# A change to a kernel

A Trainium2 kernel in Tile for eight cores. Each change is traced through the code before it is run; then its result is given, and at the end why.

## The inputs

From the reference program:

~~~python
D_MODEL = 2048
BATCH = 1
SEQ = 256
DEPTH = 2
N_A = DEPTH // 2
N_B = DEPTH - N_A
A_HEADS = 16
Q_LORA = 512
KV_LORA = 512
NOPE_DIM = 128
ROPE_DIM = 64
V_DIM = 128
ROPE_THETA = 10000.0
B_HEADS = 16
B_HEAD_DIM = 128
D_FF = 4 * D_MODEL
Q_BLOCK = 128
NORM_EPS = 1e-6
kernel_name = "yoco_mla_stickbreaking_trunk"
_drawn_inputs = setup_float32
def setup_float32(seed: int = 0) -> dict:
    key = jax.random.key(0)
    ks = jax.random.split(key, 24)
    f32 = jnp.float32
    def w(k, shape, fan_in):
        return jax.random.normal(k, shape, f32) * (fan_in ** -0.5)
    def gain(k, shape):
        return 1.0 + 0.05 * jax.random.normal(k, shape, f32)
    return {
        "x": jax.random.normal(ks[0], (BATCH, SEQ, D_MODEL), f32),
        "a_pre_g": gain(ks[1], (N_A, D_MODEL)),
        "a_post_g": gain(ks[2], (N_A, D_MODEL)),
        "a_w_dq_dkv": w(ks[3], (N_A, D_MODEL, Q_LORA + KV_LORA + ROPE_DIM), D_MODEL),
        "a_q_norm_g": gain(ks[4], (N_A, Q_LORA)),
        "a_kv_norm_g": gain(ks[5], (N_A, KV_LORA)),
        "a_w_uq": w(ks[6], (N_A, Q_LORA, A_HEADS * (NOPE_DIM + ROPE_DIM)), Q_LORA),
        "a_w_ukv": w(ks[7], (N_A, KV_LORA, A_HEADS * (NOPE_DIM + V_DIM)), KV_LORA),
        "a_w_o": w(ks[8], (N_A, A_HEADS * V_DIM, D_MODEL), A_HEADS * V_DIM),
        "kv_norm_g": gain(ks[9], (D_MODEL,)),
        "w_kv_shared": w(ks[10], (D_MODEL, 2 * B_HEADS * B_HEAD_DIM), D_MODEL),
        "b_pre_g": gain(ks[11], (N_B, D_MODEL)),
        "b_post_g": gain(ks[12], (N_B, D_MODEL)),
        "b_w_q": w(ks[13], (N_B, D_MODEL, B_HEADS * B_HEAD_DIM), D_MODEL),
        "b_w_o": w(ks[14], (N_B, B_HEADS * B_HEAD_DIM, D_MODEL), B_HEADS * B_HEAD_DIM),
        "mlp_pre_g": gain(ks[15], (DEPTH, D_MODEL)),
        "mlp_post_g": gain(ks[16], (DEPTH, D_MODEL)),
        "mlp_w_up": w(ks[17], (DEPTH, D_MODEL, D_FF), D_MODEL),
        "mlp_w_down": w(ks[18], (DEPTH, D_FF, D_MODEL), D_FF),
    }
def setup_float32(seed=0):
    import zlib
    import numpy as np
    out = dict(_drawn_inputs(seed))
    spreads = {}
    factors = {'b_pre_g': 6.251}
    for name, (base, spread) in spreads.items():
        noise = np.random.default_rng([zlib.crc32(name.encode()), seed]).standard_normal(out[name].shape)
        drawn = base * np.exp(spread * noise) if base else spread * noise
        out[name] = __import__('jax').numpy.asarray(drawn.astype(out[name].dtype))
    for name, factor in factors.items():
        out[name] = (out[name] * factor).astype(out[name].dtype)
    return out
def setup_inputs():
    return {k: jnp.asarray(v).astype(jnp.bfloat16) for k, v in setup_float32(0).items()}
~~~

## The kernel

This version passes the check below.

~~~python
import numpy as np
import ml_dtypes
import concourse.bass as bass
import concourse.tile as tile
from concourse import mybir
BF = mybir.dt.bfloat16
F32 = mybir.dt.float32
ACT = mybir.ActivationFunctionType
ALU = mybir.AluOpType
AX = mybir.AxisListType
ALL8 = ("core_a", "core_b", "hbm")
EPS = 1e-6
D = 2048
NC_ = 16
NEG = -1.0e30
def input_shard_spec():
    return {
        "a_w_uq": (None, None, ALL8),
        "a_w_ukv": (None, None, ALL8),
        "a_w_o": (None, ALL8, None),
        "b_w_q": (None, None, ALL8),
        "b_w_o": (None, ALL8, None),
        "mlp_w_up": (None, None, ALL8),
        "mlp_w_down": (None, ALL8, None),
    }
def _tables():
    p = np.arange(128)
    ident = np.eye(128, dtype=np.float32)
    ones = np.ones((128, 128), np.float32)
    causal_kq = np.where(p[:, None] > p[None, :], NEG, 0.0)
    causal_qk = np.where(p[None, :] > p[:, None], NEG, 0.0)
    strict_kq = np.where(p[:, None] >= p[None, :], NEG, 0.0)
    sel = (p[:, None] % 16 == np.arange(16)[None, :]).astype(np.float32)
    own = (p[:, None] // 8 == np.arange(16)[None, :]).astype(np.float32)
    tb = np.concatenate([ident, ones, causal_kq, causal_qk, strict_kq, sel, own], axis=1).astype(ml_dtypes.bfloat16)
    pos = np.arange(256, dtype=np.float32)
    inv = (10000.0 ** (-np.arange(0, 64, 2, dtype=np.float32) / 64)).astype(np.float32)
    ang = (pos[:, None] * inv[None, :]).astype(np.float32)
    c, s = np.cos(ang).T, np.sin(ang).T
    cos = np.concatenate([c, c, c, c], axis=0)
    sin = np.concatenate([-s, s, -s, s], axis=0)
    suffix = np.where(p[:, None] > p[None, :], -1.0, 0.0)
    return tb, np.concatenate([cos, sin, suffix], axis=1).astype(np.float32)
class _Pinned:
    def __init__(self, tc, eng):
        self.tc, self.eng, self.last, self.on = tc, eng, None, False
    def __getattr__(self, name):
        f = getattr(self.eng, name)
        def call(*a, **k):
            i = f(*a, **k)
            if self.on and self.last is not None:
                self.tc.add_manual_dep(i.ins, self.last.ins.name,
                                       mybir.DependencyInfo(mybir.DependencyClass.NoSync, mybir.DependencyReason.DATA),
                                       reason="issue order")
            if hasattr(i, "ins"):
                self.last = i
            return i
        return call
def kernel(tc, ins, outs):
    nc = tc.nc
    ins = {k: v[:] for k, v in ins.items()}
    out = outs[0][0]
    V, A, T, P, SY = _Pinned(tc, nc.vector), _Pinned(tc, nc.scalar), nc.tensor, nc.gpsimd, nc.sync
    def pinned(fn, *a):
        V.on = A.on = True
        r = fn(*a)
        V.on = A.on = False
        return r
    tb_np, tf_np = _tables()
    tb_d = nc.inline_tensor(tb_np, name="tbl_b")
    tf_d = nc.inline_tensor(tf_np, name="tbl_f")
    pid = SY.partition_id()
    import contextlib
    es = contextlib.ExitStack()
    with es:
        cst = es.enter_context(tc.sbuf_pool(name="cst", bufs=1))
        wk = es.enter_context(tc.sbuf_pool(name="wk", bufs=2))
        wp = es.enter_context(tc.sbuf_pool(name="wp", bufs=8))
        ea_es = contextlib.ExitStack()
        ea = ea_es.enter_context(tc.sbuf_pool(name="ea", bufs=1))
        pb = es.enter_context(tc.psum_pool(name="pb", bufs=6))
        py = es.enter_context(tc.psum_pool(name="py", bufs=1))
        def ps(dt=F32, cols=512):
            return pb.tile([128, cols], dt, tag="big", name="psb")
        def w_(shape, dt, tag, bufs=None):
            return wk.tile(shape, dt, tag=tag, name=tag, **({"bufs": bufs} if bufs else {}))
        A.preload_act_table_set("natural_log_exp_and_others")
        recent = []
        win = [3]
        def ld(dst, src):
            i = SY.dma_start(out=dst, in_=src)
            window = win[0]
            if len(recent) >= window:
                tc.add_manual_dep(i.ins, recent[-window].ins.name,
                                  mybir.DependencyInfo(mybir.DependencyClass.Sync, mybir.DependencyReason.DATA),
                                  reason="load window")
            recent.append(i)
        def ldw(dst, src, n):
            m = dst.shape[1] // n
            for i in range(n):
                ld(dst[:, m * i:m * i + m], src[:, m * i:m * i + m])
        rows = lambda ap: ap.rearrange("(c p) -> c p", p=128)
        kpf = lambda ap: ap.rearrange("(c p) f -> p c f", p=128)
        x2 = ins["x"][0]
        dq = ins["a_w_dq_dkv"][0]
        tb = cst.tile([128, tb_np.shape[1]], BF, name="tb")
        ident, ones, m_kq, m_qk, m_st, sel, own = (
            tb[:, 0:128], tb[:, 128:256], tb[:, 256:384], tb[:, 384:512], tb[:, 512:640], tb[:, 640:656], tb[:, 656:672])
        g0r = ea.tile([24, 128], BF, name="g0r")
        g1r = ea.tile([128, 128], BF, name="g1r")
        A.dma_start(out=tb[:], in_=tb_d[:, :])
        A.dma_start(out=g0r[0:16, :], in_=rows(ins["a_pre_g"].flatten()))
        tf = cst.tile([128, 640], F32, name="tf")
        cosT, sinT, sufF = tf[:, 0:256], tf[:, 256:512], tf[:, 512:640]
        cf = cst.tile([128, 3, 128], F32, name="cf")
        nonesF, onesF, identF = cf[:, 0, :], cf[:, 1, :], cf[:, 2, :]
        jk = ea.tile([128, 128], BF, name="jk")
        P.memset(jk[:], 0.25)
        P.memset(nonesF, -1.0)
        P.memset(onesF, 1.0)
        xt = [ea.tile([128, D], BF, name=f"x{h}") for h in range(2)]
        wdq = ea.tile([128, 16, 128], BF, name="wdq")
        for k in range(2):
            ld(xt[0][:, 1024 * k:1024 * k + 1024], x2[0:128, 1024 * k:1024 * k + 1024])
        dqc = kpf(dq[:, bass.ds(pid * 128, 128)])
        ldw(wdq[:], dqc, 2)
        wuq = ea.tile([128, 4, 384], BF, name="wuq")
        ld(wuq[:], kpf(ins["a_w_uq"][0]))
        wkr = ea.tile([128, 16, 64], BF, name="wkr")
        ldw(wkr[:], kpf(dq[:, 1024:1088]), 2)
        ld(tf[:, 0:512], tf_d[:, 0:512])
        wukv = ea.tile([128, 4, 2, 256], BF, name="wukv")
        ldw(wukv[:].rearrange("p c h f -> p c (h f)"), kpf(ins["a_w_ukv"][0]), 2)
        for k in range(2):
            ld(xt[1][:, 1024 * k:1024 * k + 1024], x2[128:256, 1024 * k:1024 * k + 1024])
        A.dma_start(out=g0r[16:20, :], in_=rows(ins["a_q_norm_g"].flatten()))
        A.dma_start(out=g0r[20:24, :], in_=rows(ins["a_kv_norm_g"].flatten()))
        P.dma_start(out=g1r[0:16, :], in_=rows(ins["a_post_g"].flatten()))
        P.dma_start(out=g1r[16:48, :], in_=rows(ins["mlp_pre_g"].flatten()))
        P.dma_start(out=g1r[48:80, :], in_=rows(ins["mlp_post_g"].flatten()))
        P.dma_start(out=g1r[80:96, :], in_=rows(ins["kv_norm_g"].flatten()))
        P.dma_start(out=g1r[96:112, :], in_=rows(ins["b_pre_g"].flatten()))
        P.dma_start(out=g1r[112:128, :], in_=rows(ins["b_post_g"].flatten()))
        xo = ea.tile([32, D], BF, name="xo")
        for h in range(2):
            ld(xo[16 * h:16 * h + 16, :], x2[bass.ds(pid * 16 + 128 * h, 16), :])
        wo = [None, None]
        def load_wo(i, pool):
            wo[i] = pool.tile([128, 2, D], BF, name=f"wo{i}")
            src = (ins["a_w_o"] if i == 0 else ins["b_w_o"])[0]
            for j in range(2):
                for k in range(2):
                    ld(wo[i][:, k, 1024 * j:1024 * j + 1024], src[128 * k:128 * k + 128, 1024 * j:1024 * j + 1024])
        load_wo(0, ea)
        ld(sufF, tf_d[:, 512:640])
        up, dn = [[], []], [[], []]
        def load_mlp(l, extra=(), mid=None):
            extra = list(extra)
            for i in range(4):
                t = extra.pop(0) if extra else wp.tile([128, 4096], BF, tag="mw", name=f"up{l}{i}")
                tv = t[:].rearrange("p (c f) -> p c f", c=16)
                ldw(tv, kpf(ins["mlp_w_up"][l][:, 256 * i:256 * i + 256]), 4)
                up[l].append(tv)
            if mid:
                mid()
            for i in range(4):
                t = extra.pop(0) if extra else wp.tile([128, 4096], BF, tag="mw", name=f"dn{l}{i}")
                dn[l].append(t[:].rearrange("p (k f) -> p k f", k=2))
            for j in range(2):
                for i in range(4):
                    src = ins["mlp_w_down"][l][256 * i:256 * i + 256, :].rearrange("(k p) f -> p k f", p=128)
                    for k in range(2):
                        ld(dn[l][i][:, k, 1024 * j:1024 * j + 1024], src[:, k, 1024 * j:1024 * j + 1024])
        load_mlp(0, mid=lambda: win.__setitem__(0, 4))
        lat = [cst.tile([128, 8, 128], BF, name=f"lat{h}") for h in range(2)]
        rsb = [[cst.tile([128, 1024], BF, name=f"rs{h}{j}") for j in range(2)] for h in range(2)]
        agb = [cst.tile([128, 8, 256], BF, name=f"ag{h}") for h in range(2)]
        sgb = [cst.tile([128, 8, 16], F32, name=f"sg{h}") for h in range(2)]
        fin = agb
        hres = [cst.tile([128, 16, 16], F32, name=f"h{h}") for h in range(2)]
        hgn = [cst.tile([128, 16, 16], F32, name=f"hg{h}") for h in range(2)]
        epsc = cst.tile([128, 1], F32, name="epsc")
        V.memset(epsc[:], EPS)
        kr = cst.tile([128, 2, 256], BF, name="kr")
        V.memset(kr[:], 0.0)
        g = cst.tile([128, 152], F32, name="g")
        gg = cst.tile([128, 4, 16], F32, name="gg")
        xT = [ea.tile([128, 16, 128], BF, name=f"xT{h}") for h in range(2)]
        evx = [ea.tile([128, 128], F32, name=f"evx{h}") for h in range(2)]
        rx = [ea.tile([128, 128], F32, name=f"rx{h}") for h in range(2)]
        wqr = ea.tile([128, 4, 2, 64], BF, name="wqr")
        wqx = ea.tile([128, 4, 2, 64], BF, name="wqx")
        qT = cst.tile([128, 2, 256], BF, name="qT")
        qr = cst.tile([128, 256], BF, name="qr")
        kT = cst.tile([128, 2, 256], BF, name="kT")
        vt = [cst.tile([128, 2, 128], BF, name=f"v{h}") for h in range(2)]
        oT = [cst.tile([128, 2, 128], BF, name=f"oT{h}") for h in range(2)]
        ev2 = [cst.tile([128, 16], F32, name=f"ev2{h}") for h in range(2)]
        hid = [cst.tile([128, 8, 128], BF, name=f"hid{h}") for h in range(2)]
        shared = [t[:] for t in lat + rsb[0] + rsb[1] + agb + sgb]
        cc = es.enter_context(tc.collective(replica_groups=[list(range(8))], shared_outs=shared, sems=34))
        slot = iter(cc.sems)
        def send(dst, src, **pat):
            s = next(slot)
            inc = cc.remote_dma_broadcast_einops(dst, src, remote_sem=s, **pat)
            cc.wait_inc(s, inc, acquire=[dst])
        es.enter_context(tc.manual_schedule(engines={mybir.EngineType.PE}))
        gv = lambda i: g[:, 16 * i:16 * i + 16]
        g_apost, g_mpre, g_mpost, g_kvn, g_bpre, g_bpost, g_apre = (
            gv(0), [gv(1), gv(2)], [gv(3), gv(4)], gv(5), gv(6), gv(7), gv(8))
        g_q, g_kv = g[:, 144:148], g[:, 148:152]
        def bct(ap, n=16):
            return ap.unsqueeze(2).to_broadcast([128, ap.shape[1], n])
        def b1(ap, n=2):
            return ap.unsqueeze(1).to_broadcast([128, n, ap.shape[1]])
        def rstd(dst, src, scale, shape, bias=None):
            ln = w_(shape, F32, "ln")
            A.activation(ln[:], src, ACT.Ln, scale=scale, bias=bias[:] if bias is not None else 0.0)
            A.activation(dst, ln[:], ACT.Exp, scale=-0.5)
        ab = lambda ap, a=2: ap.rearrange("p (a b) -> p a b", a=a)
        fl = lambda ap: ap.rearrange("p a b -> p (a b)")
        def e_(shape, dt, tag):
            return ea.tile(shape, dt, tag=tag, name=tag)
        def spin(n):
            pj = py.tile([128, 16, 16], F32, tag="y", name="pyt")
            for _ in range(n):
                T.matmul(pj[:, 0:8, :].rearrange("p a b -> p (a b)"), lhsT=jk[:], rhs=jk[:], start=True, stop=True)
        def gains0():
            pg = ps(BF, 32)
            T.transpose(pg[:, 0:24], g0r[:], ident[0:24, 0:24])
            V.tensor_copy(g[:, 128:144], pg[:, 0:16])
            V.tensor_copy(g[:, 144:152], pg[:, 16:24])
        def gains1():
            pg = ps(BF, 128)
            T.transpose(pg[:], g1r[:], ident)
            V.tensor_copy(g[:, 0:128], pg[:])
            V.tensor_tensor(gg[:, 0, :], g_apost, g_mpre[0], ALU.mult)
            V.tensor_tensor(gg[:, 1, :], g_bpost, g_mpre[1], ALU.mult)
        def x_tr(h):
            for b in range(4):
                p_ = ps(BF, 512)
                for i in range(4):
                    T.transpose(p_[:, 128 * i:128 * i + 128], xt[h][:, 128 * (4 * b + i):128 * (4 * b + i) + 128], ident)
                if b == 3 or h == 0:
                    V.tensor_tensor(xT[h][:, 4 * b:4 * b + 4, :], ab(p_[:], 4), bct(g_apre[:, 4 * b:4 * b + 4], 128), ALU.mult)
                else:
                    for i in range(4):
                        A.activation(xT[h][:, 4 * b + i, :], p_[:, 128 * i:128 * i + 128], ACT.Copy,
                                     scale=g_apre[:, 4 * b + i:4 * b + i + 1])
        lsi = [None, None]
        def latent(h):
            pl = ps()
            for c in range(16):
                T.matmul(pl[:, 0:128], lhsT=wdq[:, c, :], rhs=xT[h][:, c, :], start=c == 0, stop=c == 15)
            ls = w_([128, 128], BF, "ls")
            lsi[h] = V.tensor_copy(ls[:], pl[:, 0:128])
            send(lat[h][:], ls[:], repeat="R p f -> S p R f")
        vxs = [None, None]
        def vx_sq(h):
            vx = w_([128, 2], F32, "vx")
            vxs[h] = vx
            o = agb[h][:].rearrange("p r f -> p (r f)")
            for k in range(2):
                cs = slice(1024 * k, 1024 * k + 1024)
                A.activation(o[:, cs], xt[h][:, cs], ACT.Square, accum_out=vx[:, k:k + 1])
                yield
        def vx_fin(h):
            vx = w_([128, 1], F32, "vxm")
            V.tensor_tensor(vx[:], vxs[h][:, 0:1], vxs[h][:, 1:2], ALU.add)
            V.tensor_scalar(vx[:], vx[:], 1.0 / D, EPS, ALU.mult, ALU.add)
            dg = e_([128, 128], F32, "dg")
            V.tensor_scalar(dg[:], identF, vx[:], None, ALU.mult)
            pv = ps()
            T.matmul(pv[:, 0:128], lhsT=onesF, rhs=dg[:], start=True, stop=True)
            V.tensor_scalar(evx[h][:], pv[:, 0:128], EPS, None, ALU.mult)
            rstd(rx[h][:], pv[:, 0:128], 1.0, [128, 128])
        def krope(h):
            tk = slice(128 * h, 128 * h + 128)
            pk = ps()
            for c in range(16):
                T.matmul(pk[0:64, 0:128], lhsT=wkr[:, c, :], rhs=xT[h][:, c, :], start=c == 0, stop=c == 15)
            yield
            kw = e_([64, 2, 128], F32, "kw")
            V.last, V.on = lgi[h], True
            V.tensor_tensor(kw[:, 0, :], pk[0:64, 0:128], rx[h][0:64, :], ALU.mult)
            V.on = False
            V.tensor_copy(kw[0:32, 1, :], kw[32:64, 0, :])
            V.tensor_copy(kw[32:64, 1, :], kw[0:32, 0, :])
            V.tensor_tensor(kw[:, 0, :], kw[:, 0, :], cosT[0:64, tk], ALU.mult)
            V.tensor_tensor(kw[:, 1, :], kw[:, 1, :], sinT[0:64, tk], ALU.mult)
            V.tensor_tensor(kr[0:64, 0, tk], kw[:, 0, :], kw[:, 1, :], ALU.add)
            V.tensor_copy(kr[64:128, 1, tk], kr[0:64, 0, tk])
            yield
        def prep_uq():
            V.last, V.on = lsi[0], True
            w4 = wuq[:].rearrange("p c (h f) -> p c h f", h=2)
            V.tensor_copy(wqr[:], w4[:, :, :, 128:192])
            V.on = False
            V.tensor_copy(wqx[:, :, :, 0:32], w4[:, :, :, 160:192])
            V.tensor_copy(wqx[:, :, :, 32:64], w4[:, :, :, 128:160])
        def prep_xo():
            po = ps(BF, 512)
            for c in range(16):
                T.transpose(po[:, 32 * c:32 * c + 32], xo[:, 128 * c:128 * c + 128], ident[0:32, 0:32])
            pv = po[:].rearrange("p (c h t) -> p c h t", c=16, h=2)
            for h in range(2):
                V.tensor_copy(hres[h][:], pv[:, :, h, :])
                V.tensor_tensor(hgn[h][:], hres[h][:], bct(g_mpre[0]), ALU.mult)
        lgi = [None, None]
        def qkv_a(h):
            tk = slice(128 * h, 128 * h + 128)
            lg = e_([128, 8, 128], BF, f"lg{h}")
            V.on = A.on = h == 1
            lgi[h] = V.tensor_tensor(lg[:, 0:4, :], lat[h][:, 0:4, :], bct(g_q, 128), ALU.mult)
            sq = e_([128, 8, 128], BF, f"sql{h}")
            A.activation(sq[:], lat[h][:], ACT.Square)
            V.on = A.on = False
            P.tensor_tensor(lg[:, 4:8, :], lat[h][:, 4:8, :], bct(g_kv, 128), ALU.mult)
            pq = ps()
            for j in range(2):
                for c in range(4):
                    T.matmul(pq[:, 128 * j:128 * j + 128], lhsT=wuq[:, c, 192 * j:192 * j + 128], rhs=lg[:, c, :], start=c == 0, stop=c == 3)
            pst = ps()
            for j in range(2):
                for c in range(4):
                    T.matmul(pst[:, 128 * j:128 * j + 128], lhsT=ones, rhs=sq[:, 4 * j + c, :], start=c == 0, stop=c == 3)
            for j, w in enumerate((wqr, wqx)):
                for c in range(4):
                    T.matmul(pq[:, 256 + 128 * j:384 + 128 * j], lhsT=fl(w[:, c, :, :]), rhs=lg[:, c, :], start=c == 0, stop=c == 3)
            ms = e_([128, 2, 128], F32, "ms")
            V.scalar_tensor_tensor(ms[:], ab(pst[:, 0:256]), 1.0 / 512, b1(evx[h][:]), ALU.mult, ALU.add)
            s = e_([128, 2, 128], F32, f"s2{h}")
            ln = e_([128, 2, 128], F32, "lns")
            A.activation(ln[:], ms[:], ACT.Ln)
            A.activation(s[:], ln[:], ACT.Exp, scale=-0.5)
            yield
            pk = ps()
            for j in range(2):
                for c in range(4):
                    T.matmul(pk[:, 128 * j:128 * j + 128], lhsT=wukv[:, c, j, 0:128], rhs=lg[:, 4 + c, :], start=c == 0, stop=c == 3)
            cs = e_([128, 2, 128], F32, "csq")
            P.tensor_tensor(cs[:, 0, :], cosT[:, tk], s[:, 0, :], ALU.mult)
            P.tensor_tensor(cs[:, 1, :], sinT[:, tk], s[:, 0, :], ALU.mult)
            V.on = h == 1
            V.tensor_tensor(qT[:, :, tk], ab(pq[:, 0:256]), s[:, 0:1, :].to_broadcast([128, 2, 128]), ALU.mult)
            V.on = False
            V.tensor_tensor(cs[:], cs[:], ab(pq[:, 256:512]), ALU.mult)
            V.tensor_tensor(qr[:, tk], cs[:, 0, :], cs[:, 1, :], ALU.add)
            V.tensor_tensor(kT[:, :, tk], ab(pk[:, 0:256]), s[:, 1:2, :].to_broadcast([128, 2, 128]), ALU.mult)
            pv = ps()
            for c in range(4):
                T.matmul(pv[:, 0:256], lhsT=lg[:, 4 + c, :], rhs=wukv[:, c, :, 128:256], start=c == 0, stop=c == 3)
            pc = py.tile([128, 16], F32, tag="st", name="pst")
            T.matmul(pc[:, 0:1], lhsT=s[0:1, 1, :], rhs=onesF[0:1, 0:1], start=True, stop=True)
            yield
            col = w_([128, 1], F32, "col")
            A.activation(col[:], pc[:, 0:1], ACT.Copy)
            A.activation(fl(vt[h][:]), pv[:, 0:256], ACT.Copy, scale=col[:])
        def attn_a(h):
            tk = slice(128 * h, 128 * h + 128)
            nk = h + 1
            pS, pT = ps(), ps()
            for j in range(2):
                o = pS[:, 256 * j:256 * j + 128 * nk]
                T.matmul(o, lhsT=qT[:, j, tk], rhs=kT[:, j, 0:128 * nk], start=True, stop=False)
                T.matmul(o, lhsT=qr[:, tk], rhs=kr[:, j, 0:128 * nk], start=False, stop=False)
                T.matmul(pS[:, 256 * j + 128 * h:256 * j + 128 * h + 128], lhsT=ident, rhs=m_qk, start=False, stop=True)
            nm = w_([128, 2], F32, "nm")
            V.tensor_reduce(nm[:], ab(pS[:])[:, :, 0:128 * nk], AX.X, ALU.max, negate=True)
            dm = w_([128, 2, 128], BF, "dm")
            for j in range(2):
                V.tensor_scalar(dm[:, j, :], ident, nm[:, j:j + 1], None, ALU.mult)
            yield
            for kb in range(nk):
                ks = slice(128 * kb, 128 * kb + 128)
                for j in range(2):
                    o = pT[:, 256 * kb + 128 * j:256 * kb + 128 * j + 128]
                    T.matmul(o, lhsT=kT[:, j, ks], rhs=qT[:, j, tk], start=True, stop=False)
                    T.matmul(o, lhsT=kr[:, j, ks], rhs=qr[:, tk], start=False, stop=False)
                    if kb == h:
                        T.matmul(o, lhsT=ident, rhs=m_kq, start=False, stop=False)
                    T.matmul(o, lhsT=ones, rhs=dm[:, j, :], start=False, stop=True)
            pt = w_([128, 512], BF, "pt")
            A.activation(pt[:, 0:256 * nk], pT[:, 0:256 * nk], ACT.Exp, scale=192.0 ** -0.5)
            yield
            po = ps()
            for kb in range(nk):
                T.matmul(po[:, 256:512], lhsT=ones, rhs=pt[:, 256 * kb:256 * kb + 256], start=kb == 0, stop=kb == nk - 1)
            for j in range(2):
                for kb in range(nk):
                    T.matmul(po[:, 128 * j:128 * j + 128], lhsT=vt[kb][:, j, :],
                             rhs=pt[:, 256 * kb + 128 * j:256 * kb + 128 * j + 128], start=kb == 0, stop=kb == nk - 1)
            rs = w_([128, 256], F32, "rsum", 1)
            ln = w_([128, 256], F32, "lsum", 1)
            A.activation(ln[:], po[:, 256:512], ACT.Ln)
            A.activation(rs[:], ln[:], ACT.Exp, scale=-1.0)
            V.tensor_tensor(fl(oT[h][:]), po[:, 0:256], rs[:], ALU.mult)
        def evac_send(h, prods):
            for j in range(2):
                sb = w_([128, 1024], BF, "send", 4)
                pp = [ps(), ps()]
                yield from prods[j](pp)
                A.activation(sb[:, 0:512], pp[0][:], ACT.Copy)
                V.tensor_copy(sb[:, 512:1024], pp[1][:])
                send(rsb[h][j][:], sb[:], rearrange="R (S t) f -> S (R t) f", sizes={"t": 16})
                yield
        def evac_send4(h, prods):
            for j in range(2):
                sb = w_([128, 1024], BF, "send", 4)
                pp = [ps(), ps()]
                gen = prods[j](pp, True)
                for gi in range(2):
                    o = 512 * gi
                    for _ in range(2):
                        next(gen, None)
                    A.activation(sb[:, o:o + 512], pp[gi][:], ACT.Copy)
                    send(rsb[h][j][:, o:o + 512], sb[:, o:o + 512], rearrange="R (S t) f -> S (R t) f", sizes={"t": 16})
                    yield
        def wo_(i, h):
            def mk(pi):
                def mm(pp):
                    for gi in range(2):
                        c0 = 1024 * pi + 512 * gi
                        for j in range(2):
                            T.matmul(pp[gi][:], lhsT=oT[h][:, j, :], rhs=wo[i][:, j, c0:c0 + 512], start=j == 0, stop=j == 1)
                    return iter(())
                return mm
            return evac_send(h, [mk(pi) for pi in range(2)])
        def stat_mm(sq):
            pst = py.tile([128, 16], F32, tag="st", name="pst")
            for c in range(16):
                T.matmul(pst[:], lhsT=ones, rhs=sq[:, c, :], start=c == 0, stop=c == 15)
            return pst
        def post(h, gcrit, gpost, gnext2, mlp, mode):
            pyt = py.tile([128, 16, 16], F32, tag="y", name="pyt")
            sq = w_([128, 16, 16], BF, "sq")
            t1 = w_([128, 16, 16], F32, "t1")
            pst = py.tile([128, 16], F32, tag="st", name="pst")
            def part_sum(j):
                for c in range(8 * j, 8 * j + 8):
                    T.matmul(pst[:], lhsT=ones, rhs=sq[:, c, :], start=c == 0, stop=c == 15)
            for j in range(2):
                cs = slice(8 * j, 8 * j + 8)
                for c in range(8 * j, 8 * j + 8):
                    T.matmul(pyt[:, c, :], lhsT=rsb[h][j][:, 128 * (c % 8):128 * (c % 8) + 128], rhs=sel, start=True, stop=True)
                if j == 1:
                    part_sum(0)
                A.activation(sq[:, cs, :], pyt[:, cs, :], ACT.Square)
                V.tensor_tensor(t1[:, cs, :], pyt[:, cs, :], bct(gcrit[:, cs]), ALU.mult)
                yield
            part_sum(1)
            r = w_([128, 16], F32, "r")
            if mlp:
                ms = w_([128, 16], F32, "msp")
                V.scalar_tensor_tensor(ms[:], pst[:], 1.0 / D, ev2[h][:], ALU.mult, ALU.add)
                rstd(r[:], ms[:], 1.0, [128, 16])
            else:
                rstd(r[:], pst[:], 1.0 / D, [128, 16], epsc)
            rb = b1(r[:], 16)
            V.tensor_tensor(t1[:], t1[:], rb, ALU.mult)
            hb = w_([128, 256], BF, "hb")
            hb3 = hb[:].rearrange("p (c t) -> p c t", c=16)
            V.tensor_tensor(hb3, t1[:], hgn[h][:] if mode == "mlp" else hres[h][:], ALU.add)
            send(agb[h][:], hb[:], repeat="R p f -> S p R f")
            if mode == "mlp":
                t2 = w_([128, 16, 16], F32, "t2")
                V.on = True
                V.tensor_tensor(t2[:], pyt[:], bct(gpost), ALU.mult)
                V.tensor_tensor(t2[:], t2[:], rb, ALU.mult)
                V.tensor_tensor(hres[h][:], t2[:], hres[h][:], ALU.add)
                V.on = False
            else:
                V.tensor_tensor(hres[h][:], t1[:], hres[h][:], ALU.add)
            sq2 = w_([128, 16, 16], BF, "sq")
            A.activation(sq2[:], hres[h][:], ACT.Square)
            yield
            pst2 = stat_mm(sq2)
            if mode == "mlp":
                v = w_([128, 16], F32, "v")
                V.tensor_scalar(v[:], pst2[:], 1.0 / D, EPS, ALU.mult, ALU.add)
                V.scalar_tensor_tensor(ev2[h][:], v[:], EPS, v[:], ALU.mult, ALU.mult)
            else:
                sr = w_([128, 16], F32, "sr")
                rstd(sr[:], pst2[:], 1.0 / D, [128, 16], epsc)
                send(sgb[h][:], sr[:], repeat="R p f -> S p R f")
                V.tensor_tensor(hgn[h][:], hres[h][:], bct(gnext2), ALU.mult)
        hTs, evc = [None, None], [None, None]
        def fin_prep(h):
            hp = hgn[h][:].rearrange("p a b -> p (a b)")
            V.tensor_copy(hp.rearrange("p (e t c) -> p c e t", e=2, c=8), hres[h][:].rearrange("p (c e) t -> p c e t", e=2))
            yield
            pf = ps(F32, 256)
            for e in range(2):
                T.matmul(pf[:, 128 * e:128 * e + 128], lhsT=hp[:, 128 * e:128 * e + 128], rhs=identF, start=True, stop=True)
            hTs[h] = w_([128, 256], F32, "hT")
            V.tensor_copy(hTs[h][:], pf[:])
            evc[h] = w_([128, 1], F32, "evc")
            tmp = w_([128, 16], F32, "v")
            V.scalar_tensor_tensor(tmp[:], ev2[h][:], 1.0, own, ALU.mult, ALU.mult, accum_out=evc[h][:])
        def fin_(h, g_, splits):
            pyt = py.tile([128, 16, 16], F32, tag="y", name="pyt")
            pst = py.tile([128, 16], F32, tag="st", name="pst")
            sq = w_([128, 16, 16], BF, "sq")
            t1 = w_([128, 256], F32, "t1")
            t1v = t1[:].rearrange("p (e t c) -> p c e t", e=2, c=8)
            c0 = 0
            for c1 in splits:
                for c in range(c0, c1):
                    T.matmul(pyt[:, c, :], lhsT=rsb[h][c // 8][:, 128 * (c % 8):128 * (c % 8) + 128], rhs=sel, start=True, stop=True)
                A.activation(sq[:, c0:c1, :], pyt[:, c0:c1, :], ACT.Square)
                V.tensor_tensor(t1v[:, c0 // 2:c1 // 2], pyt[:, c0:c1, :].rearrange("p (c e) t -> p c e t", e=2),
                                bct(g_[:, c0:c1]).rearrange("p (c e) t -> p c e t", e=2), ALU.mult)
                yield
                for c in range(c0, c1):
                    T.matmul(pst[:], lhsT=ones, rhs=sq[:, c, :], start=c == 0, stop=c == 15)
                c0 = c1
            pf = ps(F32, 256)
            for e in range(2):
                T.matmul(pf[:, 128 * e:128 * e + 128], lhsT=t1[:, 128 * e:128 * e + 128], rhs=identF, start=True, stop=True)
            tmp = w_([128, 16], F32, "v")
            vc = w_([128, 1], F32, "vc")
            V.scalar_tensor_tensor(tmp[:], pst[:], 1.0 / D, own, ALU.mult, ALU.mult, accum_out=vc[:])
            lc, rc = w_([128, 1], F32, "lc"), w_([128, 1], F32, "rc")
            A.activation(lc[:], vc[:], ACT.Ln, bias=evc[h][:])
            A.activation(rc[:], lc[:], ACT.Exp, scale=-0.5)
            fs = w_([128, 256], BF, "fs")
            V.scalar_tensor_tensor(fs[:], pf[:], rc[:], hTs[h][:], ALU.mult, ALU.add)
            dst = out[128 * h:128 * h + 128, :].rearrange("(r t) (c f) -> (t c) r f", t=16, f=256)
            n = 64 if h == 0 else 32
            for k in range(128 // n):
                q = slice(n * k, n * k + n)
                send(fin[h][q], fs[q, :], repeat="R p f -> S p R f")
                (SY if k % 2 == 0 else A).dma_start(out=dst[q], in_=fin[h][q])
        def hsrc(h, c):
            return agb[h][:].rearrange("p r (c t) -> p r c t", c=16)[:, :, c, :]
        def r8(ap):
            return ap.rearrange("p (r t) -> p r t", r=8)
        def up_(l, h):
            for q in range(2):
                p_ = ps()
                for j in range(4):
                    n = 4 * q + j
                    for c in range(16):
                        T.matmul(r8(p_[:, 128 * j:128 * j + 128]),
                                 lhsT=up[l][n // 2][:, c, 128 * (n % 2):128 * (n % 2) + 128], rhs=hsrc(h, c),
                                 start=c == 0, stop=c == 15)
                        if c == 7:
                            yield
                    if j == 3:
                        rl = w_([128, 512], F32, "rl")
                        A.activation(rl[:], p_[:], ACT.Relu)
                        V.tensor_tensor(fl(hid[h][:, 4 * q:4 * q + 4, :]), rl[:], p_[:], ALU.mult)
                    yield
        def down_(l, h, last=False):
            def mk(pi):
                def mm(pp, by_group=False):
                    order = [(0, 0), (1, 0), (0, 1), (1, 1)] if pi == 0 and not by_group else [(0, 0), (0, 1), (1, 0), (1, 1)]
                    for n, (gi, kh) in enumerate(order):
                        c0 = 1024 * pi + 512 * gi
                        for k in range(4 * kh, 4 * kh + 4):
                            T.matmul(pp[gi][:], lhsT=hid[h][:, k, :], rhs=dn[l][k // 2][:, k % 2, c0:c0 + 512],
                                     start=k == 0, stop=k == 7)
                        if n < 3 or by_group:
                            yield
                return mm
            return (evac_send4 if last else evac_send)(h, [mk(pi) for pi in range(2)])
        def prep_b():
            for c in range(16):
                V.on = A.on = True
                V.tensor_scalar(wq[:, c, :], wq[:, c, :], g_bpre[:, c:c + 1], 128.0 ** -0.5, ALU.mult, ALU.mult)
                V.tensor_scalar(wkv[:, c, :, :], wkv[:, c, :, :], g_kvn[:, c:c + 1], None, ALU.mult)
                V.on = A.on = False
                yield
        def qkv_b(h):
            tk = slice(128 * h, 128 * h + 128)
            sb = b1(sgb[h][:].rearrange("p r t -> p (r t)"))
            p1 = ps()
            specs = [(0, wq, None, 0), (1, wq, None, 1), (2, wkv, 0, 0), (3, wkv, 0, 1), (0, wkv, 1, 0), (1, wkv, 1, 1)]
            for n, (i, w, sec, hd) in enumerate(specs):
                if n == 4:
                    p2 = ps()
                p_ = p1 if n < 4 else p2
                for c in range(16):
                    l = w[:, c, 128 * hd:128 * hd + 128] if sec is None else w[:, c, sec, 128 * hd:128 * hd + 128]
                    T.matmul(r8(p_[:, 128 * i:128 * i + 128]), lhsT=l, rhs=hsrc(h, c), start=c == 0, stop=c == 15)
                    if c == 7:
                        yield
                if n == 3:
                    V.tensor_tensor(qT[:, :, tk], ab(p1[:, 0:256]), sb, ALU.mult)
                    V.tensor_tensor(kT[:, :, tk], ab(p1[:, 256:512]), sb, ALU.mult)
                yield
            vT = w_([128, 2, 128], BF, "vT")
            V.tensor_tensor(vT[:], ab(p2[:, 0:256]), sb, ALU.mult)
            yield
            p3 = ps(BF, 256)
            for j in range(2):
                T.transpose(p3[:, 128 * j:128 * j + 128], vT[:, j, :], ident)
            A.activation(fl(vt[h][:]), p3[:], ACT.Copy)
        def attn_b(h):
            tk = slice(128 * h, 128 * h + 128)
            nk = h + 1
            W = 256 * nk
            pz = ps()
            for kb in range(nk):
                for j in range(2):
                    o = pz[:, 256 * kb + 128 * j:256 * kb + 128 * j + 128]
                    T.matmul(o, lhsT=kT[:, j, 128 * kb:128 * kb + 128], rhs=qT[:, j, tk], start=True, stop=kb != h)
                    if kb == h:
                        T.matmul(o, lhsT=ident, rhs=m_st, start=False, stop=True)
            z = pz[:, 0:W]
            az = w_([128, 512], F32, "az", 1)
            A.activation(az[:, 0:W], z, ACT.Abs)
            A.activation(az[:, 0:W], az[:, 0:W], ACT.Exp, scale=-1.0)
            A.activation(az[:, 0:W], az[:, 0:W], ACT.Ln, bias=1.0)
            sp = w_([128, 512], F32, "sp", 1)
            V.scalar_tensor_tensor(sp[:, 0:W], z, 0.0, az[:, 0:W], ALU.max, ALU.add)
            zl = w_([128, 512], F32, "zl", 1)
            V.scalar_tensor_tensor(zl[:, 0:W], z, 0.0, az[:, 0:W], ALU.min, ALU.subtract)
            yield
            pu = ps()
            for kb in range(nk):
                o = pu[:, 256 * kb:256 * kb + 256]
                T.matmul(o, lhsT=sufF, rhs=sp[:, 256 * kb:256 * kb + 256], start=True, stop=kb == nk - 1)
                if kb < nk - 1:
                    T.matmul(o, lhsT=nonesF, rhs=sp[:, 256:512], start=False, stop=True)
            V.tensor_tensor(zl[:, 0:W], zl[:, 0:W], pu[:, 0:W], ALU.add)
            pt = w_([128, 512], BF, "pt")
            A.activation(pt[:, 0:W], zl[:, 0:W], ACT.Exp)
            yield
            po = ps()
            for j in range(2):
                for kb in range(nk):
                    T.matmul(po[:, 128 * j:128 * j + 128], lhsT=vt[kb][:, j, :],
                             rhs=pt[:, 256 * kb + 128 * j:256 * kb + 128 * j + 128], start=kb == 0, stop=kb == nk - 1)
            V.tensor_copy(fl(oT[h][:]), po[:, 0:256])
        def run(*gs):
            for q in gs:
                for _ in q:
                    pass
        def step(q, n=1):
            for _ in range(n):
                next(q, None)
        def weave(main, at):
            k = 0
            for _ in main:
                for q in at.get(k, ()):
                    next(q, None)
                k += 1
        def every(bg, n, m, at=None):
            t = {k: list(v) for k, v in (at or {}).items()}
            for k in range(0, m, n):
                t.setdefault(k, []).append(bg)
            return t
        V.tensor_copy(identF, ident)
        vq = [vx_sq(h) for h in range(2)]
        spin(28)
        gains0()
        run(vq[0])
        x_tr(0)
        spin(6)
        latent(0)
        spin(8)
        vx_fin(0)
        prep_uq()
        kr_ = [krope(h) for h in range(2)]
        qa = [qkv_a(h) for h in range(2)]
        aa = [attn_a(h) for h in range(2)]
        step(kr_[0])
        spin(12)
        step(qa[0])
        run(kr_[0])
        step(qa[0])
        x_tr(1)
        run(qa[0])
        step(aa[0])
        step(aa[0])
        pinned(step, vq[1])
        latent(1)
        run(aa[0])
        pinned(run, vq[1])
        step(kr_[1])
        gains1()
        prep_xo()
        w0 = wo_(0, 0)
        run(w0)
        spin(4)
        vx_fin(1)
        spin(16)
        step(qa[1])
        mkpost = lambda l, h: post(h, gg[:, l, :], g_apost if l == 0 else g_bpost, None, False, "mlp")
        p0, p1 = mkpost(0, 0), mkpost(0, 1)
        step(p0)
        run(kr_[1])
        step(qa[1])
        step(p0)
        run(qa[1])
        step(p0)
        step(aa[1])
        step(aa[1])
        run(aa[1])
        u = up_(0, 0)
        step(u, 4)
        run(wo_(0, 1))
        run(p0)
        ea_es.close()
        la = es.enter_context(tc.sbuf_pool(name="la", bufs=1, reuse_waits="tile"))
        wq = la.tile([128, 16, 256], BF, name="wq")
        wkv = la.tile([128, 16, 2, 256], BF, name="wkv")
        ldw(wq[:], kpf(ins["b_w_q"][0]), 4)
        for j in range(2):
            ldw(wkv[:, :, j, :], kpf(ins["w_kv_shared"][:, bass.ds(pid * 256 + 2048 * j, 256)]), 4)
        load_wo(1, la)
        weave(u, {4: [p1], 6: [p1], 8: [p1]})
        load_mlp(1, [la.tile([128, 4096], BF, name=f"mwx{i}") for i in range(3)])
        weave(down_(0, 0), {1: [p1]})
        pbg = prep_b()
        q0 = post(0, g_mpost[0], g_mpost[0], g_mpre[1], True, "b")
        weave(up_(0, 1), every(pbg, 1, 16, {3: [q0], 5: [q0], 7: [q0]}))
        run(pbg)
        weave(down_(0, 1), {0: [q0], 1: [q0]})
        q1 = post(1, g_mpost[0], g_mpost[0], g_mpre[1], True, "b")
        k0, k1 = qkv_b(0), qkv_b(1)
        ab0, ab1 = attn_b(0), attn_b(1)
        step(k0, 3)
        step(q1)
        step(k0, 2)
        step(q1)
        step(k0, 1)
        step(q1)
        step(k0, 2)
        step(ab0)
        step(k0, 4)
        step(ab0)
        run(k0)
        step(q1)
        step(k1, 2)
        run(ab0, q1)
        run(wo_(1, 0))
        p0 = mkpost(1, 0)
        step(k1, 5)
        step(p0)
        step(k1, 1)
        step(p0)
        step(k1, 1)
        step(p0)
        step(ab1)
        run(k1)
        u = up_(1, 0)
        step(u, 2)
        step(ab1)
        step(u, 2)
        step(p0)
        run(ab1)
        step(u, 2)
        run(wo_(1, 1))
        p1 = mkpost(1, 1)
        weave(u, {4: [p1], 5: [p1], 7: [p1]})
        weave(down_(1, 0), {3: [p1], 4: [p1]})
        f0 = fin_(0, g_mpost[1], (8, 16))
        fp = [fin_prep(h) for h in range(2)]
        weave(up_(1, 1), {0: [fp[0]], 1: [fp[0]], 3: [f0], 5: [f0], 7: [f0], 9: [fp[1]], 11: [fp[1]]})
        run(*fp, f0)
        run(down_(1, 1, True))
        run(fin_(1, g_mpost[1], (8, 12, 16)))
~~~

## The check

Each version is built for the chip and then run in the instruction-level simulator with its race detector on. The run must end, and the outputs must be finite and agree with the reference within bounds. A version can fail by a data race, a semaphore race, a deadlock, NaN or inf, wrong values, a read of memory that it has not written, or a refusal by the build. The simulator fills memory that was never written with NaN and refuses most reads of bytes that still belong to an earlier tile. Tile gives a tile its slot at its first write; tiles of one tag take their slots in the order in which the code first writes them, while other ready work may be reordered; a deadlock over slots is found when the kernel is built.

## Change 1, to the kernel above

~~~diff
--- before.py
+++ after.py
@@ -270,10 +270,12 @@
             V.tensor_scalar(vx[:], vx[:], 1.0 / D, EPS, ALU.mult, ALU.add)
             dg = e_([128, 128], F32, "dg")
             V.tensor_scalar(dg[:], identF, vx[:], None, ALU.mult)
+            yield
             pv = ps()
             T.matmul(pv[:, 0:128], lhsT=onesF, rhs=dg[:], start=True, stop=True)
             V.tensor_scalar(evx[h][:], pv[:, 0:128], EPS, None, ALU.mult)
             rstd(rx[h][:], pv[:, 0:128], 1.0, [128, 128])
+            yield
         def krope(h):
             tk = slice(128 * h, 128 * h + 128)
             pk = ps()
@@ -316,10 +318,12 @@
             A.activation(sq[:], lat[h][:], ACT.Square)
             V.on = A.on = False
             P.tensor_tensor(lg[:, 4:8, :], lat[h][:, 4:8, :], bct(g_kv, 128), ALU.mult)
+            yield
             pq = ps()
             for j in range(2):
                 for c in range(4):
                     T.matmul(pq[:, 128 * j:128 * j + 128], lhsT=wuq[:, c, 192 * j:192 * j + 128], rhs=lg[:, c, :], start=c == 0, stop=c == 3)
+            yield
             pst = ps()
             for j in range(2):
                 for c in range(4):
@@ -347,6 +351,7 @@
             V.tensor_tensor(cs[:], cs[:], ab(pq[:, 256:512]), ALU.mult)
             V.tensor_tensor(qr[:, tk], cs[:, 0, :], cs[:, 1, :], ALU.add)
             V.tensor_tensor(kT[:, :, tk], ab(pk[:, 0:256]), s[:, 1:2, :].to_broadcast([128, 2, 128]), ALU.mult)
+            yield
             pv = ps()
             for c in range(4):
                 T.matmul(pv[:, 0:256], lhsT=lg[:, 4 + c, :], rhs=wukv[:, c, :, 128:256], start=c == 0, stop=c == 3)
@@ -366,7 +371,9 @@
                 T.matmul(o, lhsT=qr[:, tk], rhs=kr[:, j, 0:128 * nk], start=False, stop=False)
                 T.matmul(pS[:, 256 * j + 128 * h:256 * j + 128 * h + 128], lhsT=ident, rhs=m_qk, start=False, stop=True)
             nm = w_([128, 2], F32, "nm")
+            V.on = h == 1
             V.tensor_reduce(nm[:], ab(pS[:])[:, :, 0:128 * nk], AX.X, ALU.max, negate=True)
+            V.on = False
             dm = w_([128, 2, 128], BF, "dm")
             for j in range(2):
                 V.tensor_scalar(dm[:, j, :], ident, nm[:, j:j + 1], None, ALU.mult)
@@ -660,16 +667,17 @@
         spin(6)
         latent(0)
         spin(8)
-        vx_fin(0)
+        vf = [vx_fin(h) for h in range(2)]
+        run(vf[0])
         prep_uq()
         kr_ = [krope(h) for h in range(2)]
         qa = [qkv_a(h) for h in range(2)]
         aa = [attn_a(h) for h in range(2)]
         step(kr_[0])
         spin(12)
-        step(qa[0])
+        step(qa[0], 3)
         run(kr_[0])
-        step(qa[0])
+        step(qa[0], 2)
         x_tr(1)
         run(qa[0])
         step(aa[0])
@@ -679,24 +687,28 @@
         run(aa[0])
         pinned(run, vq[1])
         step(kr_[1])
+        step(vf[1])
         gains1()
         prep_xo()
         w0 = wo_(0, 0)
         run(w0)
-        spin(4)
-        vx_fin(1)
-        spin(16)
-        step(qa[1])
+        run(vf[1])
+        spin(18)
+        step(qa[1], 2)
         mkpost = lambda l, h: post(h, gg[:, l, :], g_apost if l == 0 else g_bpost, None, False, "mlp")
         p0, p1 = mkpost(0, 0), mkpost(0, 1)
         step(p0)
+        step(qa[1])
         run(kr_[1])
         step(qa[1])
         step(p0)
+        step(qa[1])
+        step(p0)
         run(qa[1])
-        step(p0)
         step(aa[1])
+        spin(16)
         step(aa[1])
+        spin(10)
         run(aa[1])
         u = up_(0, 0)
         step(u, 4)
~~~

### Trace

1. The hunks in order.
- `vx_fin` gains two yields: one after `dg`, one at the end. It becomes a generator; touches tag `dg` and a `big` PSUM tile.
- `qkv_a` gains a yield after the GpSimd `lg[:, 4:8, :]` product and one after the first `pq` matmuls.
- `qkv_a` gains a yield after `kT`, before `pv` and `pc`.
- `attn_a` pins the `nm` reduce for h=1.
- Driver, first part: `vf` list, `run(vf[0])`, `step(qa[0], 3)`, `step(qa[0], 2)`.
- Driver, second part: `step(vf[1])` before `gains1()`, `run(vf[1])`, `spin(18)`, `step(qa[1], 2)`, and `qa[1]`, `p0`, `aa[1]` and `spin` interleaved anew. Touches tags `big`, `y` and `st`.

2. `vx_fin` as a generator. Every call must now be driven. `run(vf[0])` drives h=0 to its end at the place of the old call. For h=1, `step(vf[1])` runs to the yield after `dg`, and `run(vf[1])` finishes. `vxs[1]` is set by `vq[1]`, which `pinned(run, vq[1])` exhausts before `step(vf[1])`. So `vxs[h][:, 0:1]` finds a tile written by both Square activations. `identF` and `onesF` are written before. `rx[1]` is written in `run(vf[1])`; its reader, the `kw` multiply of `krope(1)`, comes in `run(kr_[1])`, later. `evx[1]` is read by `ms` in the third segment of `qa[1]`, also later than `run(vf[1])`. `dg` has one slot, and dg(0) is last read by the matmul of `run(vf[0])`, issued long before dg(1). This closes.

3. Segments of `qkv_a` after the change, counted by yields:
- S1: `lg`, `sq`.
- S2: first `pq` matmuls.
- S3: `pst` (here from `ps()`, tag `big`), the `wqr`/`wqx` matmuls, `ms`, `s`.
- S4: `pk`, `cs`, `qT`, `qr`, `kT`.
- S5: `pv`, then `pc = py.tile([128, 16], F32, tag="st", name="pst")` and its matmul.
- S6: `col`, `vt`.
For h=0, `step(qa[0], 3)` covers S1 to S3, which is the old first step. `step(qa[0], 2)` covers S4 and S5, the old second step. `run(qa[0])` covers S6. The head-0 order is unchanged.

4. Pin state. `V.on = h == 1` in S1 is cleared again before the new yield, and in S4 it is cleared right after the `qT` multiply. No new yield falls with the flag up. `krope(1)` sets `V.last = lgi[1]`; S1 of `qa[1]` has run in `step(qa[1], 2)` before `run(kr_[1])`, so `lgi[1]` is an instruction, not None.

5. The `nm` pin. With h=1 it must follow the previous Vector instruction, traced in `p0` or `qa[1]`. Could this close a cycle? The predecessors are the `hres` update of `p0` and its inputs; none reads `nm`, `dm` or anything of `attn_a(1)`. The pin itself makes no cycle.

6. Order around `p0`, for head 1, as the driver now calls it:
- `step(qa[1], 2)`: S1, S2.
- `step(p0)`: first step of `post(0)`.
- `step(qa[1])`: S3.
- `run(kr_[1])`.
- `step(qa[1])`: S4.
- `step(p0)`: second step of `post`.
- `step(qa[1])`: S5.
- `step(p0)`: third step of `post`.
- `run(qa[1])`: S6.

7. What each `post` step writes. First step, j=0: eight matmuls into `pyt[:, 0:8]`, Square, `t1`, yield. Second step, j=1: eight matmuls into `pyt[:, 8:16]`, then `if j == 1: part_sum(0)`, which issues `T.matmul(pst[:], ..., start=c == 0, stop=c == 15)` for c = 0..7, then Square, `t1`, yield. Third step: `part_sum(1)`, c = 8..15, then `ms`/`rstd` read `pst`. So between the second and third step the accumulator `pst` of tag `st` is first written, half accumulated, with its last eight matmuls and its only reader still to be traced.

8. How many slots does `st` have? `py = es.enter_context(tc.psum_pool(name="py", bufs=1))`, and neither `post` nor `qkv_a` gives another count. There is one slot. `pc` in S5 takes the same tag and pool.

9. Can `pc` get its slot? It is first written in S5, between the second and third steps of `p0`. The tag's preceding holder by first write is the `pst` of `p0`, from `part_sum(0)`. A release depends on all accessors of the tile, and for `pst` these include the eight matmuls of `part_sum(1)` and the `rstd` activation (`rstd(r[:], pst[:], ...)`, as `mlp` is False). So the `pc` matmul waits for `part_sum(1)`.

10. Can `part_sum(1)` go ahead of the `pc` matmul? Both are TensorE instructions, and `es.enter_context(tc.manual_schedule(engines={mybir.EngineType.PE}))` keeps that engine in the written order. `part_sum(1)` is written after S5. The Trainium skill's TensorE page also says matmuls start and complete in program order; only LDWEIGHTS are pulled ahead. So `pc` waits for `part_sum(1)` and `part_sum(1)` stands behind `pc`. This is a cycle, independent of timing.

11. Would the order before the change have the same trap? There the old second step of `qa[1]` ended with the `pc` matmul, and only then came the second `step(p0)` with `part_sum(0)`. The `pst` waited for `pc`, whose reader is `A.activation(col[:], pc[:, 0:1], ACT.Copy)` on ScalarE, with no later TensorE instruction needed. The release could be met, although `run(qa[1])` came after. The inserted yield after `kT` is what moves `pc` past `part_sum(0)`.

12. Could `pst` of `p0` take its slot at the `py.tile` call in the first step? That would put it ahead of `pc` even earlier; in fact the slot comes with the first write, in step two. Either way it precedes `pc`.

13. Tag `y`. `spin(18)` writes its tile before `pyt` of `p0` is first written, so it ends before it. The `spin(16)` and `spin(10)` follow the third step of `p0`, in which `V.tensor_tensor(t2[:], pyt[:], ...)` is the last read of `pyt`. Does that read need anything after the spins on TensorE? No; it needs `pyt` alone, and the pinned chain behind it needs `rb`, from `part_sum(1)`, written before the spins. Tag `y` closes.

14. Tag `big`, six slots. Live around `step(p0)`: `pk` of `krope(1)`, then `pq`, the `big` `pst`, `pk`, `pv`. At most five are open at once, and their readers are traced without needing a later slot. This closes.

15. Weighing. The generators, pins, tag `y` and the `big` slots hold up. The `st` slot does not: `pc` of `qa[1]` is written between the two halves of an accumulation that owns the only slot, on an engine kept in program order. It is certain on every schedule and is met when slots are assigned, before any value is computed. The forecast is a deadlock, found at the build.

Verdict before the run: it deadlocks (chance of passing: 3 in 100).

### Result

The version deadlocked.

~~~text
concourse.bass_interp.DeadlockException: Deadlock detected!
Tile pst_740 (needed by I-741, InstMatmult from kernel.py::359) is waiting for a slot of tag 'st' of pool 'py' (bufs=1); all of that tag's slots are held by pst_659.
If the tiles on a line above must be live at the same time, raise bufs= for their tag or give some of them another tag.
Core 0, ins I-742, InstMatmult from kernel.py::448 deadlocked waiting for instruction I-741, InstMatmult from kernel.py::359 to start in instruction I-742
Core 0, ins I-743, InstMatmult from kernel.py::448 deadlocked waiting for instruction I-742, InstMatmult from kernel.py::448 to start in instruction I-743
Core 0, ins I-744, InstMatmult from kernel.py::448 deadlocked waiting for instruction I-743, InstMatmult from kernel.py::448 to start in instruction I-744
Core 0, ins I-752, InstActivation from kernel.py::50 deadlocked waiting for instruction I-749, InstMatmult from kernel.py::448 to complete in instruction I-752
Core 0, ins I-753, InstActivation from kernel.py::50 deadlocked waiting for instruction I-752, InstActivation from concourse/kernels/
~~~

## Trying a fix

Steps 9 and 10 found this. `pst_740` is `pc`, needed by I-741; `pst_659` is the `pst` of `p0`. I-742 to I-749 are `part_sum(1)`, and I-752 is its reader. The repair writes `pc` after the last yield, keeping the new `pv` interleave; the log is cut.

~~~diff
--- before.py
+++ after.py
@@ -356,7 +356,7 @@
             for c in range(4):
                 T.matmul(pv[:, 0:256], lhsT=lg[:, 4 + c, :], rhs=wukv[:, c, :, 128:256], start=c == 0, stop=c == 3)
+            yield
             pc = py.tile([128, 16], F32, tag="st", name="pst")
             T.matmul(pc[:, 0:1], lhsT=s[0:1, 1, :], rhs=onesF[0:1, 0:1], start=True, stop=True)
-            yield
             col = w_([128, 1], F32, "col")
             A.activation(col[:], pc[:, 0:1], ACT.Copy)
~~~

For head 1, `pc` is now first written in `run(qa[1])`, after `part_sum(1)` and the `rstd` that frees `st`. Its reader `col` follows at once, before `stat_mm` wants the slot. For head 0 no `post` is open. `pv` keeps one of six `big` slots across the third `step(p0)`, which takes none. The remaining risk is a second fault in the pin of `nm` or the moved spins, though both orders appear to close. Chance of passing: 91 in 100.

The patched version passed the check.

The run confirms the reordering: the slot of `st` goes round, and the build and simulator find no second fault (it was not run on a chip). The patch cures the fault and declares no dependency; it only moves the `pc` matmul later in the written order. All of the change stays. What it gives up is the `pc` matmul's place before the yield: for head 0 it now follows `x_tr(1)`, for head 1 the third `step(p0)`, with `col` straight behind it.

## Why change 1 failed

A tile that needs the only slot of its tag must not be first written between two parts of an accumulation that holds the slot, when that first write and the accumulation's remaining matmuls are on one engine that keeps the written order. The code gives this rule: `bufs=1` on `py`, and `tc.manual_schedule(engines={mybir.EngineType.PE})`. Before the change `pc` was traced ahead of `part_sum(0)`, and its reader `col` is on ScalarE, so its release needed no later matmul.

On a chip. The build stops while the instructions are being ordered, so no program exists and nothing reaches a chip.

The trace in hindsight. The forecast was right, and by the real cause: steps 7 to 10 decided it. One clause of step 13 is false: the `t2` multiply does not need `pyt` alone, because `V.on = True` also pins it behind the `hb` add, which needs `rb`. `part_sum(1)`, which gives `rb`, is written before the spins, so the step's conclusion does not change. Step 8's count of one slot is confirmed by "(bufs=1)" in the message. Step 11's account of the old order holds. The patched version bears out the conclusions of steps 13 and 14 that tags `y` and `big` close: it keeps `spin` on tag `y`, with `spin(16)` and `spin(10)` where the change put them, and it passed. It also bears out step 5, since the pin of `nm` stayed. Step 9 rests on the release depending on all accessors of the tile; the message agrees, since it shows the slot still held by `pst_659` while `part_sum(1)` and its reader wait.

To carry over. When the interleaving of generators changes, check each tag that they share: with all its slots held, a new tile must not be first written, on an engine kept in written order, ahead of an instruction of that engine which the release of the slot it waits for still needs.
